# A change to a kernel

A Trainium2 kernel in Tile. Each change is traced through the code before it is run; then its result is given, and at the end why.

## The inputs

From the reference program:

~~~python
D_MODEL = 1024
BATCH = 1
SEQ = 512
DEPTH = 2
N_MIXERS = 2
N_GLA_LAYERS = (DEPTH + 1) // 2
N_SWA_LAYERS = DEPTH // 2
GLA_HEADS = 4
GLA_DK = D_MODEL // 2
GLA_DV = D_MODEL
GLA_HK = GLA_DK // GLA_HEADS
GLA_HV = GLA_DV // GLA_HEADS
GLA_GATE_RANK = 16
GLA_GATE_NORMALIZER = 16.0
GLA_CHUNK = 64
GLA_IN = 2 * GLA_DK + 2 * GLA_DV + GLA_GATE_RANK
SWA_HEAD_DIM = 64
SWA_Q_HEADS = D_MODEL // SWA_HEAD_DIM
SWA_GROUP = 8
SWA_KV_HEADS = SWA_Q_HEADS // SWA_GROUP
SWA_WINDOW = 128
SWA_BLOCK = SWA_WINDOW
SWA_IN = (SWA_Q_HEADS + 2 * SWA_KV_HEADS) * SWA_HEAD_DIM
D_FF = 4 * D_MODEL
NORM_EPS = 1e-6
POOL_WINDOWS = (2, 4, 8, 16)
POOL_GROUP = D_MODEL // 8
POOL_WIDTH = POOL_GROUP * len(POOL_WINDOWS)
SSM_D_INNER = D_MODEL
SSM_HEAD_DIM = 64
SSM_HEADS = SSM_D_INNER // SSM_HEAD_DIM
SSM_GROUPS = 2
SSM_STATE = 128
SSM_CONV = 4
SSM_CHUNK = 128
SSM_CONV_DIM = SSM_D_INNER + 2 * SSM_GROUPS * SSM_STATE
EVEN_IN = POOL_WIDTH + SSM_D_INNER + SSM_CONV_DIM + SSM_HEADS
def setup_inputs(seed=0):
    out = dict(first_inputs(seed))
    for name, value in second_inputs(seed + 1).items():
        if name != "x":
            out[name + "_2"] = value
    return out
def setup_inputs(seed=0):
    import zlib
    import numpy as np
    out = dict(_drawn_inputs(seed))
    spreads = {}
    factors = {'gla_b_gate_up': 8.0,
     'swa_sinks': 7.274,
     'pool_scale_2': 3.714,
     'conv_b_2': 8.0,
     'd_skip_2': 8.0,
     'ssm_norm_w_2': 4.522,
     'q_norm_w_2': 8.0,
     'kv_norm_w_2': 5.023,
     'fgate_b_2': 29.944}
    for name, (base, spread) in spreads.items():
        noise = np.random.default_rng([zlib.crc32(name.encode()), seed]).standard_normal(out[name].shape)
        drawn = base * np.exp(spread * noise) if base else spread * noise
        out[name] = __import__('jax').numpy.asarray(drawn.astype(out[name].dtype))
    for name, factor in factors.items():
        out[name] = (out[name] * factor).astype(out[name].dtype)
    return out
~~~

## The kernel

This version passes the check below. Parts that the changes do not touch are left out, as marked.

~~~python
import numpy as np
import concourse.bass as bass
import concourse.tile as tile
from concourse import mybir
F32 = mybir.dt.float32
BF16 = mybir.dt.bfloat16
F32R = mybir.dt.float32r
U32 = mybir.dt.uint32
AF = mybir.ActivationFunctionType
ALU = mybir.AluOpType
P, T, D, NT = 128, 512, 1024, 4
NEG = -1.0e30
ALPHA = 4.0 ** 0.25
GLA_IN, SWA_IN, EVEN_IN, ODD_IN, DFF, DFF2 = 3088, 1280, 3088, 2344, 4096, 2816
def _consts():
    parts, at = [], {}
# ... lines 17 to 19 left out
        at[name] = (sum(p.shape[1] for p in parts), a.shape[1])
        parts.append(b)
    i = np.arange(P)
    same = (i[:, None] // 64) == (i[None, :] // 64)
# ... lines 24 to 43 left out
VCOLS = {}
# ... lines 45 to 54 left out
def _cvec(x):
    out = np.zeros((P, NV), np.float32)
    def put(name, a):
        c0, k = VCOLS[name]
# ... lines 59 to 92 left out
WSHAPES = {"gla_w_in": (1, D, GLA_IN), "gla_w_out": (1, D, D), "swa_w_in": (1, D, SWA_IN), "swa_w_out": (1, D, D),
# ... lines 94 to 97 left out
class Weights:
# ... lines 99 to 107 left out
    def pack(self, x):
        out = {}
        for stream, specs in self.specs.items():
            flat = np.empty(self.size[stream], np.float32)
            o = 0
            for parts, l, rows, ku, w in specs:
                b = np.concatenate([np.asarray(x[s])[l][rows][:, c] for s, c in parts], 1)
# ... lines 115 to 117 left out
            out[stream] = flat
        return out
STREAMS = {"gla_in": ["gla_w_in"], "gla_out": ["gla_w_out"], "swa_in": ["swa_w_in"], "swa_out": ["swa_w_out"],
           "up0": ["mlp_w_up"], "up1": ["mlp_w_up"], "dn0": ["mlp_w_down"], "dn1": ["mlp_w_down"],
           "ev_in": ["even_w_in_2"], "ev_out": ["even_w_out_2"], "od_in": ["odd_w_in_2"], "uq": ["w_uq_2"],
           "ukv": ["w_ukv_2"], "od_out": ["odd_w_out_2"], "gu0": ["ffn_w_gate_2", "ffn_w_up_2"],
# ... lines 124 to 140 left out
class _Rows:
    def __init__(self, tiles):
        self.tiles = tiles
    def __getitem__(self, i):
        return self.tiles[i[1]][(i[0],) + tuple(i[2:])]
class Net:
    def __init__(self, tc, I, out, weights, stack):
        self.tc, self.nc, self.I, self.out, self.W = tc, tc.nc, I, out, weights
        pool = lambda name, bufs, **k: stack.enter_context(tc.tile_pool(name=name, bufs=bufs, **k))
        self.pw = pool("w", 1)
        self.ps = pool("ps", 4, space=bass.MemoryType.PSUM)
        self.pc = pool("c", 1)
        self.n = 0
        self.raws = ["raw", "raw", "wb", "wb"]
        nc = self.nc
        self.const = self.pc.tile([P, CONSTS.shape[1]], F32, name="const")
        self.cv = self.pc.tile([P, NV], F32, name="cv")
        self.selr = self.pc.tile([P, 16], F32R, name="selr")
        self.half = self.pc.tile([P, 8], F32, name="half")
        nc.gpsimd.memset(self.half, -0.5)
        self.x = [self.pc.tile([P, D], F32, name=f"x{t}") for t in range(NT)]
        self.ident = self.cv[:, VCOLS["ident"][0] : VCOLS["ident"][0] + P]
    def c(self, name):
        o, n = CAT[name]
        return self.const[:, o : o + n]
    def swm(self):
        o = CAT["upper"][0]
        return self.const[:, o : o + 1024].rearrange("p (a c) -> p a c", a=2)[:, :, :P]
    def cam(self, n):
        o = CAT["evm"][0]
        return self.const[:, o - n : o]
    def v(self, name, k):
        return self.cv[:, VCOLS[name][0] + k : VCOLS[name][0] + k + 1]
    def nm(self, s):
        self.n += 1
        return f"{s}_{self.n}"
    def bank(self, tag):
        return self.ps.tile([P, 512], F32, tag=tag, name=self.nm("ps" + tag), bufs=4)
    def big(self, dt=F32R):
        return self.pw.tile([P, 8, T], dt, tag="T", name=self.nm("T"), bufs=6)
    def s(self, dt=F32):
        return self.pw.tile([P, 512], dt, tag="s", name=self.nm("s"), bufs=8)
    def w(self, dt=F32):
        return self.pw.tile([P, 512], dt, tag="w", name=self.nm("w"), bufs=12)
    def sm(self, n=16, bufs=12):
        return self.pw.tile([P, 16], F32, tag="sm", name=self.nm("sm"), bufs=bufs)[:, :n]
    def junk(self):
        return self.pw.tile([P, 512], BF16, tag="junk", name=self.nm("junk"), bufs=1)
    def small(self):
        b = self.pw.tile([P, 56], F32, tag="small", name=self.nm("small"), bufs=1)
        r = BROWS.index("small")
        self.nc.gpsimd.dma_start(b, self.I["bvec"][r : r + 1, :56].to_broadcast([P, 56]))
        return b
    def bcast(self, name):
        b = self.pw.tile([P, D], F32, tag="wb", name=self.nm("wb"), bufs=2)
        r = BROWS.index(name)
        self.nc.gpsimd.dma_start(b, self.I["bvec"][r : r + 1, :].to_broadcast([P, D]))
        return b
    def split(self, hi, lo, src, scale=None, bias=None):
        nc = self.nc
        if bias is not None:
            a = nc.scalar.activation(hi, src, AF.Identity, bias=bias)
            b = nc.vector.scalar_tensor_tensor(out=lo, in0=src, scalar=bias, in1=hi.bitcast(F32), op0=ALU.add, op1=ALU.subtract)
        elif scale is not None:
            a = nc.scalar.activation(hi, src, AF.Copy, scale=scale)
            b = nc.vector.scalar_tensor_tensor(out=lo, in0=src, scalar=scale, in1=hi.bitcast(F32), op0=ALU.mult, op1=ALU.subtract)
        else:
            a = nc.scalar.copy(hi, src)
            b = nc.vector.tensor_tensor(out=lo, in0=src, in1=hi.bitcast(F32), op=ALU.subtract)
        return a, b
    def mm(self, out, a, b, first, last):
        self.nc.tensor.matmul(out, a, b, start=first, stop=last)
    def mm3(self, out, ah, al, bh, bl, first, last):
        self.mm(out, ah, bh, first, False)
        self.mm(out, ah, bl, False, False)
        self.mm(out, al, bh, False, last)
    def spare(self):
        t = self.big().rearrange("p a c -> p (a c)")
        return [(t[:, 2048 * i : 2048 * i + 1024], t[:, 2048 * i + 1024 : 2048 * i + 2048]) for i in range(2)]
    def unit(self, stream, parts, l, ks, scale=None, rowmap=None, room=None):
        nc = self.nc
        rows = np.concatenate([np.arange(k * P, (k + 1) * P) for k in ks])
        if rowmap is not None:
            rows = rowmap[rows]
        ku = len(ks)
        off, w = self.W.block(stream, parts, l, rows, ku)
        n = ku * w
        tag = self.raws.pop(0) if self.raws else "raw"
        raw = self.pw.tile([P, 1024], F32, tag=tag, name=self.nm(tag), bufs=2)[:, :n]
        nc.sync.dma_start(raw, self.I["w_" + stream][off : off + P * n].rearrange("(p c) -> p c", p=P))
        if room is None:
            room = [self.pw.tile([P, 1024], F32R, tag=x, name=self.nm(x), bufs=4) for x in ("whi", "wlo")]
        h_, l_ = room
        f = lambda q, a, b: (h_[:, q * w + a : q * w + b], l_[:, q * w + a : q * w + b])
        if scale is None:
            self.split(h_[:, :n], l_[:, :n], raw)
        else:
            for q, k in enumerate(ks):
                self.split(*f(q, 0, w), raw[:, q * w : q * w + w], scale=None if scale is None else scale(k))
        return f
    def units(self, stream, parts, l, korder, scale=None, rowmap=None):
        w = sum(len(c) for _, c in parts)
        ku = 1
        while ku * 2 * w <= 1024 and ku * 2 <= len(korder):
            ku *= 2
# ... lines 246 to 259 stand in the diff
                tok = slice(256 * th, 256 * th + 256)
                for j in range(N):
                    r = self.bank("ga"[j % 2])[: ws[j], :256]
                    for ks, f in us:
                        for q, k in enumerate(ks):
                            self.mm3(r, *f(q, o[j], o[j + 1]), hi[:, k, tok], lo[:, k, tok], k == 0, k == K - 1)
                    evac(j, r, 256 * th, 256 * th + 256)
                    if j in (1, 2):
                        xT.trace(j + 2)
            return
        bs = [self.bank(tag) for _ in tiles]
        for ks, load in us:
            f = load()
            last = ks[-1] == K - 1
            for j, q in [(j, q) for j in range(N) for q in range(len(ks))] if last else [(j, q) for q in range(len(ks)) for j in range(N)]:
                k = ks[q]
                self.mm3(bs[j][: ws[j]], *f(q, o[j], o[j + 1]), hi[:, k], lo[:, k], k == 0, k == K - 1)
                if k == K - 1:
                    evac(j, bs[j][: ws[j]], 0, T)
    def mmt(self, out, act, w, first, last):
        (ah, al), (wh, wl) = act, w
        self.mm(out, ah, wh, first, False)
        self.mm(out, ah, wl, False, False)
        self.mm(out, al, wh, False, last)
    def gemm_b(self, stream, l, parts, xT, evac, scale=None, tokens=False, K=8, tag="g"):
        hi, lo = xT
        us = self.units(stream, parts, l, list(range(K)), scale)
        w = sum(len(c) for _, c in parts)
        def one(b, t, f, q, k):
            tok = slice(t * P, t * P + P)
            self.mmt(b[:, :w], (hi[:, k, tok], lo[:, k, tok]), f(q, 0, w), k == 0, k == K - 1)
            if k == K - 1:
                evac(t, b[:, :w])
        if tokens:
            us_, us = list(us), []
            for i, (ks, load) in enumerate(us_):
                if i % 2 == 0 and i < 4:
                    xT.trace(1 + i // 2)
                us.append((ks, load()))
            xT.rest()
            for t in range(NT):
                b = self.bank("g")
                for i, (ks, f) in enumerate(us):
                    if t > 0 and i == len(us) // 2:
                        xT.trace(t + 2)
                    for q, k in enumerate(ks):
                        one(b, t, f, q, k)
            return
        bs = [self.bank(tag) for _ in range(NT)]
        for ks, load in us:
            f = load()
            last = ks[-1] == K - 1
            for t, q in [(t, q) for t in range(NT) for q in range(len(ks))] if last else [(t, q) for q in range(len(ks)) for t in range(NT)]:
                one(bs[t], t, f, q, ks[q])
    def bias_rows(self, name):
        nc = self.nc
        b = self.pw.tile([P, D], F32R, tag="wb", name=self.nm("wb"), bufs=2)
# ... lines 317 to 325 left out
    def out_gemm(self, stream, src, l, K, act, bound, scale=None, rowmap=None, order1=None, bias=None):
        banks = {}
        for half in range(2):
            order = list(range(K)) if half == 0 or order1 is None else order1
            us = list(self.units(stream, [(src, np.arange(512) + 512 * half)], l, order, scale, rowmap))
# ... lines 331 to 345 left out
            rooms = self.spare() + self.spare() if half else [None]
# ... lines 347 to 355 left out
    def rstd(self, ss, n, eps, cols=1):
        r = self.sm(cols)
        self.nc.gpsimd.tensor_scalar(out=r, in0=ss, scalar1=1.0 / n, scalar2=eps, op0=ALU.mult, op1=ALU.add)
        r2 = self.sm(cols)
        self.nc.gpsimd.tensor_tensor(out=r2, in0=r, in1=self.half[:, :cols], op=ALU.pow)
        return r2
    def sumsq2(self, a, b, both=False):
        nc = self.nc
        ss = self.sm(2)
        for i, src in enumerate((a, b)):
            if both and i == 1:
                nc.vector.tensor_tensor_reduce(out=self.w(), in0=src, in1=src, scale=1.0, scalar=0.0, op0=ALU.mult, op1=ALU.add,
                                               accum_out=ss[:, 1:2])
# ... lines 369 to 373 left out
    def to_xT(self, t, halves, xT):
        nc = self.nc
        hi, lo = xT
        tok = slice(t * P, t * P + P)
        for h in range(2):
# ... lines 379 to 383 left out
            ks = slice(4 * h, 4 * h + 4)
            self.split(hi[:, ks, tok], lo[:, ks, tok], b.rearrange("p (k c) -> p k c", k=4))
    def pre(self, t, xT, norm, both=False):
# ... lines 387 to 407 left out
    def post_ln(self, t, pa, pb, g, b):
# ... lines 409 to 415 left out
        mv = self.sm(2)
# ... lines 417 to 429 left out
        xT = None if nxt == "end" else self.new_xT()
# ... lines 431 to 436 left out
        bound.xT = xT or XT(None, None)
        return bound, xT
    def start(self, norm):
        nc = self.nc
        xT = self.new_xT()
        load = lambda t: nc.sync.dma_start(self.x[t], self.I["x"][t * P : t * P + P, :])
# ... lines 443 to 455 left out
        xT.rest = rest
        return xT
    def ffn(self, xT, kind, l, post, nxt):
        nc = self.nc
        mlp = kind == "mlp"
        K = 32 if mlp else 22
        hs = [self.big(F32) for _ in range(-(-K // 8))]
        h = lambda k: hs[k // 8][:, k % 8]
        scale = (lambda k: self.v(f"mlppre{l}", k)) if mlp else None
        col = lambda n: np.arange(n * P, n * P + P)
        for g in range(8 if mlp else 11):
            if mlp:
                tiles = [("mlp_w_up", col(4 * g + j)) for j in range(4)]
                def evac(j, b, t0, t1):
# ... lines 470 to 472 left out
            else:
                tiles = [(s, col(2 * g + j)) for s in ("ffn_w_gate_2", "ffn_w_up_2") for j in range(2)]
                def evac(j, b, t0, t1):
# ... lines 476 to 482 left out
        src, stream = ("mlp_w_down", f"dn{l}") if mlp else ("ffn_w_down_2", f"fd{l}")
        bs = {(hf, t): self.bank("ga"[hf]) for hf in range(2) for t in range(NT)}
        def one(hf, t, k, ah, al, w):
            tok = slice(t * P, t * P + P)
            self.mmt(bs[hf, t], (ah[:, tok], al[:, tok]), w, k == 0, k == K - 1)
        late, rooms = [], []
        for i in range(K // 2):
            hl = []
            for k in (2 * i, 2 * i + 1):
                hh, ll = self.w(F32R), self.w(F32R)
                self.split(hh, ll, h(k))
                hl.append((hh, ll))
            for hf in range(2):
                if i >= K // 2 - 2 and not rooms:
                    rooms = self.spare()
# ... lines 498 to 512 left out
    def gla(self, xT, post, nxt):
        nc = self.nc
        scale = lambda k: self.v("mixpre0", k)
        src = "gla_w_in"
        ar = np.arange
# ... lines 518 to 521 left out
        oT = self.new_xT()
# ... lines 523 to 549 left out
        def ev_qk(names):
            def ev(j, b, t0, t1):
                kind, h = names[j]
                if kind == "q":
                    nc.vector.scalar_tensor_tensor(out=E[h], in0=b, scalar=float(128 ** -0.5), in1=E[h], op0=ALU.mult, op1=ALU.mult)
                else:
                    nc.vector.tensor_tensor(out=Ei[h], in0=b, in1=Ei[h], op=ALU.mult)
            return ev
        def qk(names):
            tiles = [(src, ar(P) + h * P + (0 if n == "q" else 512)) for n, h in names]
            self.gemm_a("gla_in", 0, tiles, xT, ev_qk(names), scale)
        def v_half(i, tokens=False):
            def ev(t, b):
                nc.scalar.copy(vv[:, t, 512 * i : 512 * i + 512], b)
            self.gemm_b("gla_in", 0, [(src, 1024 + 512 * i + ar(512))], xT, ev, scale, tokens=tokens)
        def g_half(i):
            def ev(t, b):
                nc.scalar.activation(gg[:, t, 512 * i : 512 * i + 512], b, AF.Silu)
            self.gemm_b("gla_in", 0, [(src, 2048 + 512 * i + ar(512))], xT, ev, scale)
        def head(h):
# ... lines 570 to 588 left out
            for n in range(7):
# ... lines 590 to 592 left out
                rows = slice(64 * (n % 2), 64 * (n % 2) + 64)
# ... lines 594 to 601 left out
            at = self.w()
# ... lines 603 to 605 left out
            ss = self.sm(4)
            obs = []
            for t in range(NT):
# ... lines 609 to 612 left out
                tok = slice(t * P, t * P + P)
                self.mm(r, at[:, tok], vv[:, t, hc], True, False)
                if t > 0:
                    self.mm(r, qz[0][:, tok], Sn(2 * t), False, False)
                self.mm(r, qz[1][:, tok], Sn(2 * t + 1), False, True)
                nc.scalar.activation(self.junk()[:, :256], r, AF.Square, accum_out=ss[:, t : t + 1])
            r_ = self.rstd(ss, 256, 1e-6, 4)
            on = []
            for t in range(NT):
                if t % 2 == 0:
                    on.append(self.w())
                c = slice((t % 2) * 256, (t % 2) * 256 + 256)
                nc.vector.scalar_tensor_tensor(out=on[-1][:, c], in0=obs[t // 2][:, c], scalar=r_[:, t : t + 1], in1=gg[:, t, hc], op0=ALU.mult, op1=ALU.mult)
            for j in range(2):
                b = self.bank("a")
                for t in range(NT):
                    c0 = (t % 2) * 256 + j * P
                    nc.tensor.transpose(b[:, t * P : t * P + P], on[t // 2][:, c0 : c0 + P], self.ident)
                self.split(oT[0][:, 2 * h + j], oT[1][:, 2 * h + j], b)
# ... lines 632 to 639 left out
        self.gemm_a("gla_in", 0, [(src, 3072 + ar(16))], xT, ev_glr, scale)
# ... lines 641 to 644 left out
        head(0)
        head(1)
        qk([("q", 2), ("k", 2), ("q", 3), ("k", 3)])
        v_half(1)
        g_half(1)
        head(2)
        head(3)
        bound, xT2 = self.bounder(post, nxt)
        act = lambda k, t: (oT[0][:, k, t * P : t * P + P], oT[1][:, k, t * P : t * P + P])
        self.out_gemm("gla_out", "gla_w_out", 0, 8, act, bound, scale=lambda k: self.v("gnorm", k % 2), order1=[6, 7, 0, 1, 2, 3, 4, 5])
        return xT2
    def swa(self, xT, post, nxt):
        nc = self.nc
        scale = lambda k: self.v("mixpre1", k)
        src = "swa_w_in"
        small = self.small()
# ... lines 661 to 667 stand in the diff
                n = names[j]
                if n == "k":
                    self.split(kh[:, t0:t1], kl[:, t0:t1], b, bias=self.v("swab", 8))
                elif n == "v":
                    vT = self.w()[:, : t1 - t0]
                    nc.scalar.activation(vT, b, AF.Identity, bias=self.v("swab", 9))
# ... lines 674 to 686 stand in the diff
                bk = self.bank("a")
                p = self.s()
                ps.append(p)
                k0 = max(b - 1, 0) * P
                nk = b * P + P - k0
                for hh in range(2):
                    rows = slice(64 * hh, 64 * hh + 64)
                    r = bk[:, 256 * hh : 256 * hh + nk]
                    pr = p[:, 256 * hh : 256 * hh + nk]
                    qs = slice(b * P, b * P + P)
                    self.mm3(r, qh[rows, j, qs], ql[rows, j, qs], kh[rows, k0 : k0 + nk], kl[rows, k0 : k0 + nk], True, True)
                    i = 2 * b + hh
                    m = self.swm() if b else self.c("causal")
                    v = (lambda a: a.rearrange("p (a c) -> p a c", a=2)) if b else (lambda a: a)
                    nc.vector.tensor_tensor_reduce(out=v(pr), in0=v(r), in1=m, scale=-0.125, scalar=nsink[:, 2 * j + hh : 2 * j + hh + 1],
                                                   op0=ALU.add, op1=ALU.min, accum_out=nm[:, i : i + 1])
                    nc.scalar.activation(pr, pr, AF.Exp, scale=-1.0, bias=nm[:, i : i + 1], accum_out=den[:, i : i + 1])
            def norm():
                es = self.sm(8)
                nc.vector.tensor_tensor(out=es.rearrange("p (b h) -> p b h", h=2), in0=nm.rearrange("p (b h) -> p b h", h=2),
# ... lines 707 to 710 left out
                for b in range(4):
                    for hh in range(2):
                        i = 2 * b + hh
                        pr = ps[b][:, 256 * hh : 256 * hh + (256 if b else P)]
                        nc.vector.tensor_scalar(out=pr, in0=pr, scalar1=den[:, i : i + 1], scalar2=None, op0=ALU.mult)
            return ps, [lambda b=b: block(b) for b in range(4)] + [norm]
        def values(j, ps):
            o, pT = [], {}
            def tr(kt):
                nq = 256 if kt < 3 else P
                bk = self.bank("a")
                for hh in range(2):
                    c0 = 256 * hh
                    nc.tensor.transpose(bk[:, c0 : c0 + P], ps[kt][:, c0 + (P if kt else 0) : c0 + (P if kt else 0) + P], self.ident)
                    if kt < 3:
                        nc.tensor.transpose(bk[:, c0 + P : c0 + 256], ps[kt + 1][:, c0 : c0 + P], self.ident)
                pth, ptl = self.w(F32R), self.w(F32R)
                v = lambda a: a.rearrange("p (a c) -> p a c", a=2)[:, :, :nq]
                self.split(v(pth), v(ptl), v(bk))
                pT[kt] = pth, ptl, nq
# ... lines 731 to 748 stand in the diff
        late = []
        def pair(j):
            nonlocal late
            if j < 8:
                ps, steps = scores(j)
# ... lines 754 to 760 stand in the diff
            if j < 6:
                proj([j + 2])
        bound, xT2 = self.bounder(post, nxt)
        act = lambda k, t: (oT[0][:, k, t * P : t * P + P], oT[1][:, k, t * P : t * P + P])
        self.out_gemm("swa_out", "swa_w_out", 0, 8, act, bound, rowmap=SWA_ROWS, order1=[7, 6, 0, 1, 2, 3, 4, 5], bias=bias)
        return xT2
    def even(self, xT, post, nxt):
        nc = self.nc
        src = "even_w_in_2"
        ar = np.arange
        small = self.small()
        tm = lambda a: a.rearrange("p a c -> p (a c)").rearrange("p (t c) -> p t c", t=NT)
        h8 = lambda a: a.rearrange("p (e c) -> p e c", c=64)
        b8 = lambda a: a.unsqueeze(2).to_broadcast([P, 8, 64])
        z, xs, ub = tm(self.big(F32)), None, None
        cst = self.w(F32R)
        identr, evmr, selr = cst[:, 0:128], cst[:, 128:256], self.selr[:64]
        nc.scalar.copy(identr, self.ident)
# ... lines 779 to 782 left out
        dt, da, nacs, eacs, dst, cd, t0_, t1_ = [sc[:, 64 * i : 64 * i + 64] for i in range(8)]
        Bm, Cm, Bt, cbT, prev = {}, {}, {}, {}, {}
        def z_half(i, tokens=False):
            def ev(t, b):
                nc.scalar.activation(z[:, t, 512 * i : 512 * i + 512], b, AF.Silu)
            self.gemm_b("ev_in", 0, [(src, 512 + 512 * i + ar(512))], xT, ev, tokens=tokens)
        def ev_dt(b):
            d = self.w()
            nc.scalar.activation(d[:16], b, AF.Identity, bias=self.v("dtb", 0)[:16])
            p = self.bank("a")
            for t in range(NT):
                nc.tensor.transpose(p[:, 16 * t : 16 * t + 16], d[:16, t * P : t * P + P], self.ident[:16, :16])
# ... lines 795 to 797 left out
            nc.scalar.activation(u, u, AF.Exp, scale=-1.0)
# ... lines 799 to 832 left out
        def ev(names):
            def f(j, b, t0, t1):
                nonlocal xs, ub
                n = names[j]
                if n == "dt":
                    ev_dt(b)
                elif n[0] == "B":
                    g = int(n[1])
                    Bm[g] = self.s()
                    conv(8 + g, b, Bm[g])
                    p = self.bank("a")
                    for t in range(NT):
                        nc.tensor.transpose(p[:, t * P : t * P + P], Bm[g][:, t * P : t * P + P], self.ident)
                    Bt[g] = self.s()
                    nc.scalar.copy(Bt[g], p)
                elif n[0] == "C":
                    g = int(n[1])
                    Cm[g] = self.s()
                    conv(10 + g, b, Cm[g])
                    p = self.bank("a")
                    for t in range(NT):
                        c = slice(t * P, t * P + P)
                        self.mm(p[:, c], Bm[g][:, c], Cm[g][:, c], True, True)
                    cbT[g] = self.w()
                    nc.scalar.copy(cbT[g], p)
                elif n[0] == "x":
                    i = int(n[1])
                    if xs is None:
                        xs = tm(self.big(F32))
                    y = self.w()
                    conv(i, b, y)
                    p = self.bank("a")
                    for t in range(NT):
                        nc.tensor.transpose(p[:, t * P : t * P + P], y[:, t * P : t * P + P], self.ident)
                    nc.scalar.copy(xs[:, :, i * P : i * P + P], p.rearrange("p (t c) -> p t c", t=NT))
                else:
                    if ub is None:
                        ub = self.big(F32)
                    nc.scalar.copy(ub[:, int(n[1])], b)
            return f
        def proj(names):
            base = {"u": 0, "x": 1536, "B": 2560, "C": 2816}
            cols = lambda n: 3072 + ar(16) if n == "dt" else base[n[0]] + P * int(n[1]) + ar(P)
            self.gemm_a("ev_in", 0, [(src, cols(n)) for n in names], xT, ev(names))
        def pools():
            pw = self.w()
# ... lines 879 to 897 left out
        def decays(t, g):
            tok = slice(t * P, t * P + P)
# ... lines 900 to 922 left out
        def chunk(t, g):
            tok = slice(t * P, t * P + P)
# ... lines 925 to 952 left out
        def normed(t):
            tok = slice(t * P, t * P + P)
# ... lines 955 to 957 left out
            for g in range(2):
# ... lines 959 to 963 left out
                ks = slice(4 * g, 4 * g + 4)
# ... lines 965 to 985 left out
        def act(k, t):
            tok = slice(t * P, t * P + P)
# ... lines 988 to 990 left out
    def odd(self, xT, post, nxt):
        nc = self.nc
        src = "odd_w_in_2"
        ar = np.arange
# ... lines 995 to 1000 left out
        ckn = [self.w() for _ in range(2)]
# ... lines 1002 to 1011 left out
        def ev_c(t, b):
            tok = slice(t * P, t * P + P)
# ... lines 1014 to 1016 left out
            ss = self.sm(1)
# ... lines 1018 to 1020 left out
        def fgate():
# ... lines 1022 to 1030 left out
            for r in (0, 64):
                nc.scalar.activation(NF[r : r + 8], p[:8], AF.Copy, scale=-8.0)
# ... lines 1033 to 1036 left out
        def flush():
            nonlocal late
            _weave(order, [], late)
            late = []
        def head(q, k, v, scale, out, row, decay=None):
            nonlocal late
            ps, nm, den = [], self.sm(4), self.sm(4)
            def block(b):
                n = b * P + P
                bk = self.bank("a")[:, :n]
                if decay is not None:
                    rr = slice(row, row + 64)
                    self.mm(bk, selr[rr, decay : decay + 1].to_broadcast([64, P]), NF[rr, :n], True, False)
                self.mm3(bk, *q(b), *k(n), decay is None, True)
                p = self.s()[:, :n]
                ps.append(p)
                nc.vector.tensor_tensor_reduce(out=p, in0=bk, in1=self.cam(n), scale=-scale, scalar=3.0e38, op0=ALU.add, op1=ALU.min,
                                               accum_out=nm[:, b : b + 1])
                nc.scalar.activation(p, p, AF.Exp, scale=-1.0, bias=nm[:, b : b + 1], accum_out=den[:, b : b + 1])
            def norm():
                nc.vector.reciprocal(den, den)
                for b in range(NT):
                    nc.vector.tensor_scalar(out=ps[b], in0=ps[b], scalar1=den[:, b : b + 1], scalar2=None, op0=ALU.mult)
            _weave(order, [lambda b=b: block(b) for b in range(NT)] + [norm], late)
            late = values(ps, v, out, row)
        def values(ps, v, out, row):
            m = 64 if row == 0 else P
            pT, o = {}, []
            def tr(kt):
                n = T - kt * P
                bk = self.bank("a")[:, :n]
                for b in range(kt, NT):
                    nc.tensor.transpose(bk[:, (b - kt) * P : (b - kt) * P + P], ps[b][:, kt * P : kt * P + P], self.ident)
                ph, pl = self.w(F32R)[:, :n], self.w(F32R)[:, :n]
                self.split(ph, pl, bk)
                pT[kt] = ph, pl
            def pv(kt):
                if kt == 0:
                    o.append(self.bank("a"))
                vh, vl = v(kt)
                self.mm3(o[0][:m, kt * P :], vh, vl, *pT[kt], kt == 0, kt == NT - 1)
            end = lambda: self.split(out[0], out[1], o[0][row : row + 64])
# ... lines 1079 to 1173 stand in the diff
            tok = slice(t * P, t * P + P)
            o = oF if k < 4 else oM
            return o[:, k % 4, tok], o[:, 4 + k % 4, tok]
        self.out_gemm("od_out", "odd_w_out_2", 0, 8, act, bound, order1=[6, 7, 0, 1, 2, 3, 4, 5])
        return xT2
def _arrays(x):
    x = {k: np.asarray(v) for k, v in x.items()}
    return {"x": np.ascontiguousarray(x["x"].reshape(T, D)), "consts": CONSTS, "cvec": _cvec(x), "bvec": _bvec(x),
            "wg3": _wg3(x), "poolw": np.ascontiguousarray(x["pool_w_2"][0].transpose(1, 0, 2).reshape(P, 512))}, x
def _wsize(stream):
    n = 0
    for s in STREAMS[stream]:
        _, a, b = WSHAPES[s]
        n += a * b
    return n
def _program(net, parts):
    xT = net.start(parts[0] in ("gla", "mlp0", "swa", "mlp1"))
# ... lines 1191 to 1198 left out
    for i, p in enumerate(parts):
        n = "end" if i + 1 == len(parts) else "norm" if parts[i + 1] in ("mlp0", "swa", "mlp1") else "plain"
        xT = L[p](xT, n)
ALL = ["gla", "mlp0", "swa", "mlp1", "even", "ffn0", "odd", "ffn1"]
def kernel(**inputs):
# ... lines 1204 to 1208 left out
    I = {}
    for k, a in arrays.items():
        I[k] = nc.dram_tensor("in_" + k, a.shape, mybir.dt.from_np(a.dtype), kind="ExternalInput").ap()
    for st in STREAMS:
        I["w_" + st] = nc.dram_tensor("in_w_" + st, (_wsize(st),), F32, kind="ExternalInput").ap()
    out = nc.dram_tensor("out", (T, D), F32, kind="ExternalOutput").ap()
# ... lines 1215 to 1221 left out
~~~

## The check

Each version is built for the chip and then run in the instruction-level simulator with its race detector on. The run must end, and the outputs must be finite and agree with the reference within bounds. A version can fail by a data race, a semaphore race, a deadlock, NaN or inf, wrong values, a read of memory that it has not written, or a refusal by the build. The simulator fills memory that was never written with NaN and refuses most reads of bytes that still belong to an earlier tile. Tile gives a tile its slot at its first write; tiles of one tag take their slots in the order in which the code first writes them, while other ready work may be reordered; a deadlock over slots is found when the kernel is built.

## Change 1, to the kernel above

~~~diff
--- before.py
+++ after.py
@@ -246,14 +246,14 @@
         for i in range(0, len(korder), ku):
             ks = korder[i : i + ku]
             yield ks, lambda room=None, ks=ks: self.unit(stream, parts, l, ks, scale, rowmap, room)
-    def gemm_a(self, stream, l, tiles, xT, evac, scale=None, halves=False, K=8, tag="g"):
+    def gemm_a(self, stream, l, tiles, xT, evac, scale=None, halves=False, K=8, tag="g", rooms=()):
         hi, lo = xT
         us = self.units(stream, tiles, l, list(range(K)), scale)
         ws = [len(c) for _, c in tiles]
         o = [int(v) for v in np.cumsum([0] + ws)]
         N = len(tiles)
         if halves:
-            us = [(ks, load()) for ks, load in us]
+            us = [(ks, load(*rooms[i : i + 1])) for i, (ks, load) in enumerate(us)]
             xT.trace(2)
             xT.rest()
             for th in range(2):
@@ -661,7 +661,11 @@
         nsink = self.sm()
         nc.vector.tensor_scalar(out=nsink, in0=small[:, 0:16], scalar1=-1.0, scalar2=None, op0=ALU.mult)
         qh, ql = self.big(), self.big()
-        kh, kl, vh, vl = [self.w(F32R) for _ in range(4)]
+        kh, kl = self.w(F32R), self.w(F32R)
+        rooms = [None, None] + self.spare()
+        vz = [self.pw.tile([P, 1024], F32R, tag=x, name=self.nm(x), bufs=4) for x in ("whi", "wlo")]
+        for v in vz:
+            nc.gpsimd.memset(v.bitcast(F32), 0.0)
         oT = self.new_xT()
         def ev(names):
             def f(j, b, t0, t1):
@@ -674,13 +678,15 @@
                     p = self.bank("a")[:, : t1 - t0]
                     for c in range(0, t1 - t0, P):
                         nc.tensor.transpose(p[:, c : c + P], vT[:, c : c + P], self.ident)
-                    self.split(vh[:, t0:t1], vl[:, t0:t1], p)
+                    for hh in range(2):
+                        own = lambda a: a.rearrange("p (b c) -> p b c", c=P)[:, :, 64 * hh : 64 * hh + 64]
+                        self.split(*[own(v[:, 512 * hh + t0 : 512 * hh + t1]) for v in vz], own(p))
                 else:
                     self.split(qh[:, n, t0:t1], ql[:, n, t0:t1], b, bias=self.v("swab", n))
             return f
-        def proj(names, halves=False):
+        def proj(names, halves=False, rooms=()):
             cols = lambda n: SWA_K if n == "k" else SWA_V if n == "v" else SWA_Q[n]
-            self.gemm_a("swa_in", 0, [(src, cols(n)) for n in names], xT, ev(names), scale, halves=halves)
+            self.gemm_a("swa_in", 0, [(src, cols(n)) for n in names], xT, ev(names), scale, halves=halves, rooms=rooms)
         def scores(j):
             ps, nm, den = [], self.sm(8), self.sm(8)
             def block(b):
@@ -731,18 +737,14 @@
             def pv(kt):
                 pth, ptl, nq = pT[kt]
                 if kt == 0:
-                    o.extend(self.bank("a") for _ in range(2))
-                ks = slice(kt * P, kt * P + P)
+                    o.append(self.bank("a"))
                 for hh in range(2):
-                    r = o[hh][:, kt * P : kt * P + nq]
+                    r = o[0][:, kt * P : kt * P + nq]
+                    v = [a[:, 512 * hh + kt * P : 512 * hh + kt * P + P] for a in vz]
                     c = slice(256 * hh, 256 * hh + nq)
-                    self.mm(r, vh[:, ks], pth[:, c], kt == 0, False)
-                    self.mm(r, vh[:, ks], ptl[:, c], False, False)
-                    self.mm(r, vl[:, ks], pth[:, c], False, kt == 3)
+                    self.mm3(r, *v, pth[:, c], ptl[:, c], kt == hh == 0, kt == 3 and hh == 1)
             def end():
-                for hh in range(2):
-                    rows = slice(64 * hh, 64 * hh + 64)
-                    self.split(oT[0][rows, j], oT[1][rows, j], o[hh][rows])
+                self.split(oT[0][:, j], oT[1][:, j], o[0])
             return [lambda kt=kt: tr(kt) for kt in range(4)] + [lambda kt=kt: pv(kt) for kt in range(4)] + [end]
         S, T_, V = (lambda i: ("s", i)), (lambda i: ("v", i)), (lambda i: ("v", 4 + i))
         order = [S(0), T_(0), S(1), T_(2), V(0), S(2), T_(1), V(2), S(3), T_(3), V(1), V(3), ("v", 8), S(4)]
@@ -754,7 +756,7 @@
             _weave(order, steps if j < 8 else [], late)
             if j < 8:
                 late = values(j, ps)
-        proj(["k", "v", 0, 1], halves=True)
+        proj(["k", "v", 0, 1], halves=True, rooms=rooms)
         bias = self.bias_rows("swabo")
         for j in range(9):
             pair(j)
@@ -1079,95 +1081,121 @@
             return [lambda kt=kt: tr(kt) for kt in range(NT)] + [lambda kt=kt: pv(kt) for kt in range(NT)] + [end]
         self.gemm_b("od_in", 0, [(src, np.concatenate([2056 + ar(288), 1536 + ar(8)]))], xT, ev_c, tokens=True)
         fgate()
-        fv = self.big()
-        self.gemm_b("od_in", 0, [(src, 1024 + ar(512))], xT, lambda t, b: self.split(fv[:, t], fv[:, 4 + t], b))
-        oF = None
-        def fox_qk(g):
-            d = self.big()
-            names = [(x, 2 * g + i) for i in range(2) for x in (0, 1)]
-            def ev(j, b, t0, t1):
-                at = 4 * (j % 2) + j // 2
-                self.split(d[:, at, t0:t1], d[:, at + 2, t0:t1], b)
-            self.gemm_a("od_in", 0, [(src, 512 * x + P * i + ar(P)) for x, i in names], xT, ev)
-            return d
-        def fox(g, d):
-            for h in range(4 * g, 4 * g + 4):
-                r = 64 * (h % 2)
-                rows, i = slice(r, r + 64), h // 2
-                j = i % 2
-                vc = slice(64 * h, 64 * h + 64) if r == 0 else slice(P * i, P * i + P)
-                head(lambda b, rows=rows, j=j: (d[rows, j, b * P : b * P + P], d[rows, 2 + j, b * P : b * P + P]),
-                     lambda n, rows=rows, j=j: (d[rows, 4 + j, :n], d[rows, 6 + j, :n]),
-                     lambda t, vc=vc: (fv[:, t, vc], fv[:, 4 + t, vc]), 0.125, (oF[rows, i], oF[rows, 4 + i]), r, decay=h)
-        d0 = fox_qk(0)
-        oF = self.big()
-        fox(0, d0)
-        d1 = fox_qk(1)
-        cqs = []
-        def ev_cq(t, b):
-            ss = self.sm(1)
-            nc.scalar.activation(self.junk(), b, AF.Square, accum_out=ss)
-            r = self.rstd(ss, 512, 1e-6)
-            c = self.w()
-            nc.vector.tensor_scalar(out=c, in0=b, scalar1=r, scalar2=None, op0=ALU.mult)
-            cqs.append(c)
-        self.gemm_b("od_in", 0, [(src, 1544 + ar(512))], xT, ev_cq)
-        fox(1, d1)
-        flush()
-        cq = self.big()
-        for t in range(NT):
+        ds, fv, oF, oM = {}, None, None, None
+        def fox_qk(i):
+            if i % 2 == 0:
+                ds[i // 2] = self.big()
+            d, j = ds[i // 2], i % 2
+            def ev(x, b, t0, t1):
+                self.split(d[:, 4 * x + j, t0:t1], d[:, 4 * x + j + 2, t0:t1], b)
+            self.gemm_a("od_in", 0, [(src, 512 * x + P * i + ar(P)) for x in (0, 1)], xT, ev)
+        def fox(h):
+            nonlocal oF
+            if h == 0:
+                oF = self.big()
+            r, i = 64 * (h % 2), h // 2
+            d, rows, j = ds[i // 2], slice(r, r + 64), i % 2
+            vc = slice(64 * h, 64 * h + 64) if r == 0 else slice(P * i, P * i + P)
+            head(lambda b: (d[rows, j, b * P : b * P + P], d[rows, 2 + j, b * P : b * P + P]),
+                 lambda n: (d[rows, 4 + j, :n], d[rows, 6 + j, :n]),
+                 lambda t: (fv[:, t, vc], fv[:, 4 + t, vc]), 0.125, (oF[rows, i], oF[rows, 4 + i]), r, decay=h)
+        def fox_v():
+            nonlocal fv
+            fv = self.big()
+            self.gemm_b("od_in", 0, [(src, 1024 + ar(512))], xT, lambda t, b: self.split(fv[:, t], fv[:, 4 + t], b))
+        cqs, cq, ck, mv = None, None, None, None
+        def low_rank():
+            nonlocal cqs
+            cqs = self.big(F32)
+            def ev(t, b):
+                ss = self.sm(1)
+                nc.scalar.activation(self.junk(), b, AF.Square, accum_out=ss)
+                r = self.rstd(ss, 512, 1e-6)
+                nc.vector.tensor_scalar(out=cqs[:, t], in0=b, scalar1=r, scalar2=None, op0=ALU.mult)
+            self.gemm_b("od_in", 0, [(src, 1544 + ar(512))], xT, ev)
+        def low_rank_T():
+            nonlocal cq, ck
+            cq = self.big()
+            for t in range(NT):
+                p = self.bank("g")
+                for k in range(4):
+                    nc.tensor.transpose(p[:, k * P : k * P + P], cqs[:, t, k * P : k * P + P], self.ident)
+                tok = slice(t * P, t * P + P)
+                self.split(cq[:, 0:4, tok], cq[:, 4:8, tok], p.rearrange("p (k c) -> p k c", k=4))
+            ck = [self.w(F32R) for _ in range(4)]
+            for t in range(NT):
+                tok = slice(t * P, t * P + P)
+                p = self.bank("g")
+                for k in range(2):
+                    c0 = 256 * (t % 2) + k * P
+                    nc.tensor.transpose(p[:, k * P : k * P + P], ckn[t // 2][:, c0 : c0 + P], self.ident)
+                for k in range(2):
+                    self.split(ck[k][:, tok], ck[2 + k][:, tok], p[:, k * P : k * P + P])
+        kvn, qn = (lambda k: self.v("kvn", k)), (lambda k: self.v("qn", k))
+        ckT = lambda: (_Rows(ck[:2]), _Rows(ck[2:]))
+        def mla_v():
+            nonlocal mv
+            mv = self.big()
+            vcols = np.concatenate([128 * h + 64 + ar(64) for h in range(8)])
+            self.gemm_b("ukv", 0, [("w_ukv_2", vcols)], ckT(), lambda t, b: self.split(mv[:, t], mv[:, 4 + t], b), scale=kvn, K=2)
+        ms = {}
+        def heads_T(gr, at, y, t):
             p = self.bank("g")
-            for k in range(4):
-                nc.tensor.transpose(p[:, k * P : k * P + P], cqs[t][:, k * P : k * P + P], self.ident)
+            for i in range(4):
+                nc.tensor.transpose(p[:96, i * P : i * P + P], y[:, 96 * i : 96 * i + 96], self.ident)
             tok = slice(t * P, t * P + P)
-            self.split(cq[:, 0:4, tok], cq[:, 4:8, tok], p.rearrange("p (k c) -> p k c", k=4))
-        ck = [self.w(F32R) for _ in range(4)]
-        for t in range(NT):
-            tok = slice(t * P, t * P + P)
-            p = self.bank("g")
-            for k in range(2):
-                c0 = 256 * (t % 2) + k * P
-                nc.tensor.transpose(p[:, k * P : k * P + P], ckn[t // 2][:, c0 : c0 + P], self.ident)
-            for k in range(2):
-                self.split(ck[k][:, tok], ck[2 + k][:, tok], p[:, k * P : k * P + P])
-        mv = self.big()
-        oM = self.big()
-        ckT = lambda K: (_Rows(ck[:2]), _Rows(ck[2:]))
-        cqT = (cq[:, 0:4], cq[:, 4:8])
-        kvn, qn = (lambda k: self.v("kvn", k)), (lambda k: self.v("qn", k))
-        for gr in range(2):
-            q_, k_ = self.big(), self.big()
-            def heads_T(dst, y, t):
-                p = self.bank("g")
-                for i in range(4):
-                    nc.tensor.transpose(p[:96, i * P : i * P + P], y[:, 96 * i : 96 * i + 96], self.ident)
-                tok = slice(t * P, t * P + P)
-                self.split(dst[:96, 0:4, tok], dst[:96, 4:8, tok], p[:96].rearrange("p (k c) -> p k c", k=4))
+            for i in range(2):
+                m = ms[2 * gr + i]
+                self.split(m[:96, at : at + 2, tok], m[:96, at + 2 : at + 4, tok], p[:96, 256 * i : 256 * i + 256].rearrange("p (k c) -> p k c", k=2))
+        def mla_qk(gr):
             def ev_k(t, b):
                 y = self.w()
                 y3 = y[:, :384].rearrange("p (n c) -> p n c", n=4)
                 nc.scalar.copy(y3[:, :, :64], b.rearrange("p (n c) -> p n c", n=4))
                 nc.scalar.copy(y3[:, :, 64:], kr[:, t].unsqueeze(1).to_broadcast([P, 4, 32]))
-                heads_T(k_, y, t)
+                heads_T(gr, 4, y, t)
             def ev_q(t, b):
                 y = self.w()
                 nc.scalar.copy(y[:, :384], b)
                 rope(y[:, :384].rearrange("p (n c) -> p n c", n=4)[:, :, 64:], y[:, 384:], t, 4)
-                heads_T(q_, y, t)
+                heads_T(gr, 0, y, t)
+            for i in range(2):
+                ms[2 * gr + i] = self.big()
             kcols = np.concatenate([128 * h + ar(64) for h in range(4 * gr, 4 * gr + 4)])
-            self.gemm_b("ukv", 0, [("w_ukv_2", kcols)], ckT(2), ev_k, scale=kvn, K=2)
-            self.gemm_b("uq", 0, [("w_uq_2", 384 * gr + ar(384))], cqT, ev_q, scale=qn, K=4)
-            if gr == 0:
-                vcols = np.concatenate([128 * h + 64 + ar(64) for h in range(8)])
-                self.gemm_b("ukv", 0, [("w_ukv_2", vcols)], ckT(2), lambda t, b: self.split(mv[:, t], mv[:, 4 + t], b), scale=kvn, K=2)
-            for i in range(4):
-                h = 4 * gr + i
-                r = 64 * (h % 2)
-                rows, j = slice(r, r + 64), h // 2
-                vc = slice(64 * h, 64 * h + 64) if r == 0 else slice(P * j, P * j + P)
-                head(lambda b: (q_[:96, i, b * P : b * P + P], q_[:96, 4 + i, b * P : b * P + P]),
-                     lambda n: (k_[:96, i, :n], k_[:96, 4 + i, :n]),
-                     lambda t, vc=vc: (mv[:, t, vc], mv[:, 4 + t, vc]), float(96 ** -0.5), (oM[rows, j], oM[rows, 4 + j]), r)
+            self.gemm_b("ukv", 0, [("w_ukv_2", kcols)], ckT(), ev_k, scale=kvn, K=2)
+            self.gemm_b("uq", 0, [("w_uq_2", 384 * gr + ar(384))], (cq[:, 0:4], cq[:, 4:8]), ev_q, scale=qn, K=4)
+        def mla(h):
+            nonlocal oM
+            if h == 0:
+                oM = self.big()
+            r, j, i = 64 * (h % 2), h // 2, h % 2
+            m, rows = ms[j], slice(r, r + 64)
+            vc = slice(64 * h, 64 * h + 64) if r == 0 else slice(P * j, P * j + P)
+            head(lambda b: (m[:96, i, b * P : b * P + P], m[:96, 2 + i, b * P : b * P + P]),
+                 lambda n: (m[:96, 4 + i, :n], m[:96, 6 + i, :n]),
+                 lambda t: (mv[:, t, vc], mv[:, 4 + t, vc]), float(96 ** -0.5), (oM[rows, j], oM[rows, 4 + j]), r)
+        fox_qk(0)
+        fox(0)
+        fox_v()
+        fox(1)
+        fox_qk(1)
+        fox(2)
+        fox_qk(2)
+        fox(3)
+        fox_qk(3)
+        fox(4)
+        low_rank()
+        fox(5)
+        low_rank_T()
+        fox(6)
+        mla_v()
+        fox(7)
+        mla_qk(0)
+        mla(0)
+        mla(1)
+        mla_qk(1)
+        for h in range(2, 8):
+            mla(h)
         flush()
         bound, xT2 = self.bounder(post, nxt)
         def act(k, t):
~~~

### Trace

1. The hunks, in order.
 - `gemm_a` takes `rooms` and passes one per unit when `halves`.
 - `swa` set-up: `vh, vl` (tag "w") are dropped. `vz` takes one "whi" and one "wlo" slot, zeroed on GpSimd. One `spare()` tile (tag "T") gives two rooms.
 - `ev`, branch "v": two splits per evacuation, into 64-column strips of `vz`.
 - `proj` and its first call pass `rooms`.
 - `pv`/`end`: one "a" bank instead of two, six matmuls per `kt`, one full-height split.
 - `odd`: the gemms are interleaved with the heads. New "T" tiles are `ds[0..1]`, `cqs`, and `ms[0..3]` in place of `q_, k_`.

2. Rooms. `proj(["k","v",0,1], halves=True)` has w = 512, so ku = 2 and there are 4 units. `rooms[i : i + 1]` gives None, None, then two pairs of 1024 columns; n = 2·512 = 1024 fits each. Other calls have `rooms=()`, so `load()` runs as before. Units hold two whi/wlo pairs and `vz` a third, of 4.

3. Does "T" hold in `swa`? xT 2, spare 1, `qh`, `ql` make 5. `oT` is first written in `end()`: its hi tile is the sixth, and its lo tile takes the spare's slot once the first gemm's matmuls have read it. Those matmuls stand earlier in the code and need nothing from `oT`. This fits `bufs=6`.

4. `vz` values. For th = 1, t0 = 256, t1 = 512: `own` views columns 512·hh+256 to 512·hh+512 as 2 blocks of 128 and keeps columns 64·hh to 64·hh+64, from the same strip of `p`. The rest stays zero from the memset, which Tile orders before the splits because they overwrite bytes that it writes. Head hh thus adds into output rows 64·hh to 64·hh+63 and adds zero elsewhere, which is what `end` now reads in one piece.

5. `pv` accumulation. `kt == hh == 0` sets the start flag once. At kt = 0, hh = 0 the whole bank's bits are cleared and columns 0–255 are written; hh = 1 accumulates. `order` puts kt = 2 next: columns 256–511 find clear bits and overwrite; at kt = 1, which follows, columns 128–383 add. At kt = 3, columns 384–511 add. The Trainium skill's PSUM page gives exactly this rule: without the first flag a matmul adds where the bit is set and overwrites where it is clear. The operand order in `mm3` equals the removed three lines.

6. Is the memset through `bitcast(F32)` of a tile later used as an F32R stationary operand accepted? The Trainium skill does not say, and zero has the same value in either form. No printed line refuses it.

7. `odd`, "T" slots, first part (6 slots, xT holds 2).
 - `fox_qk(0)`: `ds[0]`, 3 live.
 - `fox_v`: `fv`, 4.
 - `fox(1)` weaves head 0's values, whose `end` writes `oF`: 5.
 - `fox_qk(2)`: `ds[1]`, 6.
 - `fox(3)` is the last reader of `ds[0]`, since `ds[i // 2]` with i = 1: 5.
 - `low_rank`: `cqs`, 6. Afterwards xT is dead: `ds[1]`, `fv`, `oF`, `cqs`, 4.
 - `low_rank_T`: `cq`, 5; `cqs` then dies, 4.
 - `mla_v`: `mv`, 5. `fox(7)` ends `ds[1]`: `fv`, `oF`, `cq`, `mv`.

8. Second part. `mla_qk(0)` writes `ms[0]` and `ms[1]`: 6 live, full. `mla(0)` weaves fox head 7's values, the last reads of `fv`: 5. `mla(1)` weaves the values of MLA head 0, and `end` writes `oM`: 6. The scores of heads 0 and 1 read `ms[0]` (`j = h // 2` = 0), so it dies: 5, namely `oF`, `oM`, `mv`, `cq`, `ms[1]`.

9. `mla_qk(1)` creates `ms[2]` and `ms[3]`. `heads_T(gr, 4, y, t)` at t = 0 already writes both: `for i in range(2): m = ms[2 * gr + i]`. `ms[2]` takes slot six, and `ms[3]` is the seventh. Which holder can leave first? `oF` and `oM` are read by `out_gemm`; `mv` by every later head; `ms[1]` by the scores of heads 2 and 3, called after `mla_qk(1)`; `cq` by the "uq" gemm, the next line of `mla_qk(1)`.

10. Can the "uq" gemm run while the k evacuation waits? It needs four "g" banks. In tag order these come after the four "ukv" banks and the four `p = self.bank("g")` of `heads_T`. Each `ev_k` frees its gemm bank by copying to `y`, then p takes a free one. Every p is released only by both splits, and the second goes to `ms[3]`. So p0 to p3 fill all four "g" slots, the "uq" banks get none, `cq` keeps its slot, and `ms[3]` gets none. The ring closes.

11. Can reordering free `ms[1]` instead? Heads 2 and 3 are later in the code. Head 1's values, woven into `mla(2)`, write `self.w(F32R)` tiles. In tag order those follow the `y = self.w()` tiles of `ev_q`, which are filled from the blocked "uq" banks. The splits in `tr` therefore cannot start, `pv(0)` has no input, and its "a" bank `o` cannot be written. Head 3's scores need "a" banks that come after that one, so head 3 never reads `ms[1]` and it stays.

12. The replaced code had no such overlap. Its `q_, k_` of gr = 0 were read by all four heads' scores before gr = 1 allocated its pair, so `oF`, `cq`, `mv`, `oM` plus two made 6. Splitting by head pair, with `mla_qk(1)` moved before heads 2 and 3, keeps `ms[1]` alive for one slot too many.

13. Weighing. The `swa` changes close; the unrounded memset of step 6 is the only open point there and rests on no printed refusal. The slot cycle of steps 9–11 follows from `bufs=6` for "T" and `bufs=4` for "g" on any schedule that keeps tag order. The forecast is a deadlock over slots, found when the kernel is built, at the first write of `ms[3]`.

Verdict before the run: it deadlocks (chance of passing: 5 in 100).

### Result

The version deadlocked.

~~~text
DeadlockException: Deadlock detected!
Tile wb_2918_17806 (needed by I-17807, InstDMACopy from kernel.py::197) is waiting for a slot of tag 'wb' of pool 'w' (bufs=2); all of that tag's slots are held by wb_2681_15935, wb_2682_15937.
Tile T_2496_15197 (needed by I-15226, InstTensorCopy from kernel.py::208) is waiting for a slot of tag 'T' of pool 'w' (bufs=6); all of that tag's slots are held by T_2145_13598, T_2346_14547, T_2382_14692, T_2414_14822, T_2448_15035, T_2495_15196.
Tile psg_2512_15282 (needed by I-15294, InstMatmult from kernel.py::212) is waiting for a slot of tag 'g' of pool 'ps' (bufs=4); all of that tag's slots are held by psg_2505_15219, psg_2507_15237, psg_2509_15255, psg_2511_15273.
Tile whi_2696_16007 (needed by I-16009, InstTensorCopy from kernel.py::208) is waiting for a slot of tag 'whi' of pool 'w' (bufs=4); all of that tag's slots are held by whi_2517_15288, whi_2520_15320, whi_2690_15947, whi_2693_15977.
Tile raw_2707_16071 (needed by I-16072, InstDMACopy from kernel.py::230) is waiting for a slot of tag 'raw' of pool 'w' (bufs=2); all of that tag's slots are held by raw_2695_16005, raw_2698_16035.
If the tiles on a line above must be live at the same time, raise bufs= for their tag or give some of them another tag.
  line 1244, in kernel: with tile.TileContext(nc) as tc, ExitStack() as stack:
~~~

## Trying a fix

Steps 9 to 11 found it. `T_2496`, the tile `ms[3]`, finds all six "T" slots held, with `T_2414` (`ms[1]`) and `T_2495` (`ms[2]`) among them; `psg_2512` waits behind four held "g" banks. Heads 2 and 3 must read `ms[1]` before `mla_qk(1)`.

~~~diff
--- before.py
+++ after.py
@@ -1193,7 +1193,8 @@
         mla_qk(0)
         mla(0)
-        mla(1)
+        for h in range(1, 4):
+            mla(h)
         mla_qk(1)
-        for h in range(2, 8):
+        for h in range(4, 8):
             mla(h)
         flush()
~~~

After `mla(3)` both `ms[0]` and `ms[1]` have had their last reads, so `oF`, `oM`, `mv`, `cq`, `ms[2]` and `ms[3]` make six, within `bufs=6`. Head 3's pending values need only `mv` and tiles already granted, as at the old boundary between groups. The fox interleaving stays. What remains is a hidden fault in later slots of "w" or in the values of the new `vz` layout, which no run has yet compared. Chance of passing: 88 in 100.

The patched version passed the check.

The run confirms that the moved call clears the deadlock and that no second fault shows in the check; the patched version was not run on a chip. The patch cures the fault. It gives up placing `mla_qk(1)` ahead of heads 2 and 3, and no run tested the `swa` hunks alone. The forecast's "need only `mv` and tiles already granted" is false: `tr` takes new `self.w(F32R)` tiles and banks, and `pv` another "a" bank.

## Why change 1 failed

The rule, a slot taken at first write and kept until the last use, is Tile's; it is a rule of the build and not of the chip. Before the change, each `q_, k_` pair was made only after the scores of all four heads had been placed in the code for the previous pair. No projection therefore had to get its pair while a later head's scores still needed the previous pair, and six slots sufficed.

On a chip. The build stops while the instructions are being ordered, so no program exists and nothing reaches a chip.

The trace in hindsight. The forecast was right, by the real cause. Steps 9 and 10 decided it, and both hold. Step 11's order claims lean on `_weave`, whose body is left out, though head 2's whole weave precedes head 3 in the printed calls. Step 6's doubt about the memset through `bitcast(F32)` is settled for the check: the patched version keeps that line and the `swa` changes and passes, so they were no second fault.

To carry over. When work that shares a tag is interleaved, count the tag's live tiles at each new first write. If they exceed its slots, check whether some holder can have its last use without waiting for this very first write, whether through its data, through a slot of any tag or through tag order.
